# A change to a kernel

A Trainium2 kernel in Tile for eight cores. Each change is traced through the code before it is run; then its result is given, and at the end why.

## The inputs

From the reference program:

~~~python
D_MODEL = 1024
BATCH = 1
SEQ = 1024
DEPTH = 1
DEC_BATCH = 1
DEC_SEQ = 1024
PAST_LEN = 128
HEAD_DIM = 64
A_HEADS = 8
A_KV = 2
B_HEADS = 8
B_KV = 2
A_WIDTH = A_HEADS * HEAD_DIM
B_WIDTH = B_HEADS * HEAD_DIM
WINDOW = 128
BLOCK = 128
N_META = 16
GRID_W = 64
ROPE_THETA = 10000.0
LN_EPS = 1e-5
RMS_EPS = 1e-6
NEG_INF = -1e30
ALPHA = (2.0 * DEPTH) ** 0.25
BETA = (8.0 * DEPTH) ** -0.25
IN_SPLITS = (A_HEADS * HEAD_DIM, A_KV * HEAD_DIM, A_KV * HEAD_DIM, A_WIDTH,
             B_HEADS * HEAD_DIM, B_KV * HEAD_DIM, B_KV * HEAD_DIM, B_WIDTH,
             D_MODEL, D_MODEL)
D_IN = sum(IN_SPLITS)
kernel_name = "hybrid_window_axial_gqa_encoder"
_drawn_inputs = setup_float32
def setup_float32(seed: int = 0) -> dict:
    key = jax.random.key(0)
    ks = jax.random.split(key, 13)
    f32 = jnp.float32
    return {
        "x_prompt": jax.random.normal(ks[0], (BATCH, SEQ, D_MODEL), f32),
        "x_sample": jax.random.normal(ks[1], (DEC_BATCH, DEC_SEQ, D_MODEL), f32),
        "meta_tokens": jax.random.normal(ks[2], (N_META, D_MODEL), f32),
        "w_in": jax.random.normal(ks[3], (DEPTH, D_MODEL, D_IN), f32) * D_MODEL ** -0.5,
        "attn_a_sink": jax.random.normal(ks[4], (DEPTH, A_HEADS), f32) * 0.5,
        "q_norm_b": 1.0 + 0.02 * jax.random.normal(ks[5], (DEPTH, HEAD_DIM), f32),
        "k_norm_b": 1.0 + 0.02 * jax.random.normal(ks[6], (DEPTH, HEAD_DIM), f32),
        "w_branch_a": jax.random.normal(ks[7], (DEPTH, A_WIDTH, D_MODEL), f32) * (A_WIDTH ** -0.5 * BETA),
        "w_branch_b": jax.random.normal(ks[8], (DEPTH, B_WIDTH, D_MODEL), f32) * (B_WIDTH ** -0.5 * BETA),
        "w_out": jax.random.normal(ks[9], (DEPTH, D_MODEL, D_MODEL), f32) * (D_MODEL ** -0.5 * BETA),
        "ln_gain": 1.0 + 0.02 * jax.random.normal(ks[10], (DEPTH, D_MODEL), f32),
        "ln_bias": 0.02 * jax.random.normal(ks[11], (DEPTH, D_MODEL), f32),
    }
def setup_float32(seed=0):
    import zlib
    import numpy as np
    out = dict(_drawn_inputs(seed))
    spreads = {}
    factors = {'meta_tokens': 8.0,
     'w_in': 4.794,
     'attn_a_sink': 8.0,
     'q_norm_b': 8.0,
     'k_norm_b': 8.0,
     'w_branch_a': 5.43,
     'w_branch_b': 8.0,
     'w_out': 4.8,
     'ln_gain': 2.919,
     'ln_bias': 2.83}
    for name, (base, spread) in spreads.items():
        noise = np.random.default_rng([zlib.crc32(name.encode()), seed]).standard_normal(out[name].shape)
        drawn = base * np.exp(spread * noise) if base else spread * noise
        out[name] = __import__('jax').numpy.asarray(drawn.astype(out[name].dtype))
    for name, factor in factors.items():
        out[name] = (out[name] * factor).astype(out[name].dtype)
    return out
def setup_inputs():
    return {k: jnp.asarray(v).astype(jnp.bfloat16) for k, v in setup_float32(0).items()}
~~~

## The kernel

This version passes the check below. Parts that the changes do not touch are left out, as marked.

~~~python
import math
import numpy as np
import concourse.bass as bass
from concourse import mybir
F32 = mybir.dt.float32
F16 = mybir.dt.float16
BF = mybir.dt.bfloat16
OP = mybir.AluOpType
AF = mybir.ActivationFunctionType
AX = mybir.AxisListType
MESH = ("core_a", "core_b", "hbm")
NEG = -1.0e30
ALPHA = 2.0 ** 0.25
def input_shard_spec():
    return {
        "x_prompt": (None, MESH, None),
        "x_sample": (None, MESH, None),
    }
def _rope_tables():
# ... lines 20 to 25 left out
    tab_a = np.concatenate([ca, ca, -sa, sa], axis=1)
# ... lines 27 to 30 left out
    inv_b = theta ** (-np.arange(0, 32, 2, dtype=np.float64) / 32)
    ar, ac = row[:, None] * inv_b[None, :], col[:, None] * inv_b[None, :]
    cb = np.concatenate([np.cos(ar), np.cos(ar), np.cos(ac), np.cos(ac)], axis=1)
    sb = np.concatenate([-np.sin(ar), np.sin(ar), -np.sin(ac), np.sin(ac)], axis=1)
    return np.concatenate([tab_a, cb, sb], axis=1).astype(np.float16)
def _band_masks():
    q = np.arange(128)[:, None]
    k = np.arange(128)[None, :]
    left = np.where(k >= q, 0.0, NEG)
    right = np.where(k <= q, 0.0, NEG)
    out = np.zeros((8, 128, 400), np.float32)
    for r in range(8):
        out[r, :, 0:128] = left if r > 0 else NEG
        out[r, :, 256:384] = right if r < 7 else NEG
    return out.reshape(8 * 128, 400)
def kernel(tc, ins, outs):
    nc = tc.nc
    pe, dve, act, pool, sp = nc.tensor, nc.vector, nc.scalar, nc.gpsimd, nc.sync
    groups = [list(range(8))]
    rope = _rope_tables()
    t_real = nc.inline_tensor(np.ascontiguousarray(rope[16:]), name="rope_real")
    t_meta = nc.inline_tensor(np.ascontiguousarray(rope[:16]), name="rope_meta")
    t_mask = nc.inline_tensor(_band_masks(), name="band_mask")
    t_eye = nc.inline_tensor(np.eye(128, dtype=np.float32), name="eye")
    w_in = ins["w_in"][0].rearrange("(k p) n -> p k n", p=128)
    w_ba = ins["w_branch_a"][0].rearrange("(k p) n -> p k n", p=128)
    w_bb = ins["w_branch_b"][0].rearrange("(k p) n -> p k n", p=128)
    w_o = ins["w_out"][0].rearrange("(k p) n -> p k n", p=128)
    C_KB, C_VB, C_KA, C_VA, C_ALL = 0, 128, 258, 386, 514
# ... lines 60 to 105 stand in the diff
        recv = [cp.tile([128, 8, C_ALL], F16, name=f"recv{s}") for s in range(2)]
# ... lines 107 to 127 stand in the diff
                for s in range(2):
# ... lines 129 to 138 stand in the diff
            t2 = wp.tile([P, H * 64], F16, name=f"rt2_{tag}")
            t2v = t2[:].rearrange("p (h s e) -> p h s e", h=H, s=2)
            c = tab[0:P, 0:64].unsqueeze(1).to_broadcast([P, H, 64])
            dve.tensor_tensor(o, src.rearrange("p (h d) -> p h d", h=H), c, OP.mult)
            for s in range(2):
                sn = tab[0:P, 64 + s * 32:96 + s * 32].unsqueeze(1).to_broadcast([P, H, 32])
                dve.tensor_tensor(t2v[:, :, s, :], i[:, :, 1 - s, :], sn, OP.mult)
            return t2
        def rope_b(out, src, tab, P, H, tag):
            i = src.rearrange("p (h c s e) -> p h c s e", h=H, c=2, s=2)
            t2 = wp.tile([P, H * 64], F16, name=f"rt2_{tag}")
            t2v = t2[:].rearrange("p (h c s e) -> p h c s e", h=H, c=2, s=2)
            c = tab[0:P, 0:64].unsqueeze(1).to_broadcast([P, H, 64])
            dve.tensor_tensor(out.rearrange("p (h d) -> p h d", h=H), src.rearrange("p (h d) -> p h d", h=H), c, OP.mult)
            sv = tab[0:P, 64:128].rearrange("p (c s e) -> p c s e", c=2, s=2)
            for s in range(2):
                sn = sv[:, :, s, :].unsqueeze(1).to_broadcast([P, H, 2, 16])
# ... lines 156 to 168 stand in the diff
        mT = cp.tile([128, 8, 16], BF, name="mT")
        def do_xt(s):
            t = ps_w("xt_ps", BF, 1024)
            for k in range(8):
                pe.transpose(t[:, k * 128:(k + 1) * 128], x[s][:, k * 128:(k + 1) * 128], eyeb[:])
            v = t[:].rearrange("p (k q) -> p k q", k=8)
            dve.tensor_copy(xT[:, 0:4, s * 128:(s + 1) * 128], v[:, 0:4, :])
            act.copy(xT[:, 4:8, s * 128:(s + 1) * 128], v[:, 4:8, :])
        def do_mt():
            tm = ps_w("xt_ps", BF, 1024)
# ... lines 179 to 189 stand in the diff
            act.copy(raw[:], ps.rearrange("p (a b) -> p a b", a=2)[:, :, 0:128])
            kb = wp.tile([P, 128], F16, name=f"kb_{rt_tag}")
            t2 = rope_b(kb[:], raw[:, 1, :], tabs[1], P, 2, f"k{rt_tag}")
            dve.tensor_tensor(kb[:], kb[:], t2[:], OP.add)
            ka = wp.tile([P, 128], F16, name=f"ka_{rt_tag}")
            t2 = rope_a(ka[:], raw[:, 0, :], tabs[0], P, 2, f"k{rt_tag}")
            dve.tensor_tensor(ka[:], ka[:], t2[:], OP.add)
            dve.tensor_tensor(kb[:].rearrange("p (h d) -> p h d", h=2), kb[:].rearrange("p (h d) -> p h d", h=2),
# ... lines 198 to 204 stand in the diff
            act.copy(pack[s][:, C_VA:C_VA + 128], ps[:, 128:256])
            return ka, kb
        def kv_send(s, ka, kb):
            tp = ps_w("kt_ps", F16, 256)
# ... lines 209 to 220 stand in the diff
                r = slice(g * 64, (g + 1) * 64)
                pool.tensor_copy(kaug[s][g][r, 0:1024].rearrange("p (b k) -> p b k", b=8), recv[s][r, :, C_KB:C_KB + 128])
            for i in range(3):
                pool.tensor_copy(band[s][:, i:i + 1, :], recv[s][:, bass.ds((pid + (7 + i)) % 8, 1), C_KA:C_ALL])
        kmT = cp.tile([128, 2, 16], F16, name="kmT")
        bd = cp.tile([64, 2, 4, 64], F16, name="bd")
        def kv_meta():
            ps = ps_w("kv_ps")
            for k in range(8):
                pe.matmul(ps[0:16, :], lhsT=mT[:, k, :], rhs=wkv[:, k, :], start=(k == 0), stop=(k == 7))
            ka, kb = kv_post(ps[0:16, :], 16, (tabm_a, tabm_k), "m")
            act.copy(vm[:, :, :, 0:64], ps[0:16, :].rearrange("p (a b) -> p a b", a=2)[:, :, 128:256]
                     .rearrange("p a (g d) -> p a g d", g=2))
            return ka, kb
        def meta_finish(ka, kb):
            tp = ps_w("kt_ps", F16, 256)
            pe.transpose(tp[:, 0:16], ka[:], eyeh[0:16, 0:16])
            pe.transpose(tp[:, 16:32], kb[:], eyeh[0:16, 0:16])
            dve.tensor_copy(kmT[:], tp[:, 0:32].rearrange("p (a b) -> p a b", a=2))
            for s in range(2):
                for g in range(2):
                    pool.tensor_copy(kaug[s][g][g * 64:(g + 1) * 64, 1024:1040], kmT[g * 64:(g + 1) * 64, 1, :])
            rep = cp.tile([16, 4, 16], F16, name="rep")
            dve.tensor_copy(rep[:], eyeh[0:16, 0:16].unsqueeze(1).to_broadcast([16, 4, 16]))
            bdm = cp.tile([64, 4], F32, name="bdm")
            dve.tensor_reduce(bdm[:], eye[0:64, 0:64].rearrange("p (j m) -> p j m", j=4), axis=AX.X, op=OP.add)
            ps = ps_w("bd_ps")
            for g in range(2):
                pe.matmul(ps[0:64, g * 64:(g + 1) * 64], lhsT=rep[:].rearrange("p j m -> p (j m)"),
                          rhs=vm[:, 0, g, 0:64], start=(g == 0), stop=True, skip_group_check=True)
# ... lines 251 to 258 stand in the diff
            qr = wp.tile([128, 512], F16, name="qr")
            qp = wp.tile([128, 512], F16, name="qp", bufs=3)
            hd = qr[:].rearrange("p (g j d) -> p g j d", g=2, j=4)
            od = qp[:].rearrange("p (j g d) -> p g j d", g=2, j=4)
            if br == 0:
                t2 = rope_a(qr[:], raw[:], tab_a, 128, 8, "q")
                dve.tensor_tensor(qr[:], qr[:], t2[:], OP.add)
                dve.tensor_scalar(od, hd, 0.125, None, OP.mult)
            else:
# ... lines 268 to 275 stand in the diff
            if br == 0:
                act.copy(qTa[s][:].rearrange("p j q -> p (j q)"), tp[:])
            else:
                act.copy(qaug[s][0][0:64, :], tp[0:64, :])
                dve.tensor_copy(qaug[s][1][64:128, :], tp[64:128, :])
        u = [[cp.tile([128, 512], F16, name=f"u{br}{s}") for s in range(2)] for br in range(2)]
        def do_z(br, s):
            ps = ps_w("z_ps")
            w = (wza, wzb)[br]
            for k in range(8):
                pe.matmul(ps[:], lhsT=xT[:, k, s * 128:(s + 1) * 128], rhs=w[:, k, :], start=(k == 0), stop=(k == 7))
                if k == 3:
                    yield
            th = wp.tile([128, 512], BF, name="zth")
            act.activation(th[:], ps[:], AF.Tanh, scale=0.5)
            dve.scalar_tensor_tensor(u[br][s][:], th[:], 1.0, ps[:], OP.add, OP.mult)
            yield
        tg = cp.tile([128, 16, 256], BF, name="tg")
        wg = []
        def do_gates(c):
            ps = ps_w("g_ps")
            for i in range(2):
                w = wg[(c + i) // 4]
                for k in range(8):
                    pe.matmul(ps[:, i * 256:(i + 1) * 256], lhsT=w[:, k, ((c + i) % 4) * 128:((c + i) % 4 + 1) * 128],
                              rhs=xT[:, k, :], start=(k == 0), stop=(k == 7), skip_group_check=True)
                if i == 0:
                    yield
            act.activation(tg[:, c:c + 2, :].rearrange("p c q -> p (c q)"), ps[:], AF.Tanh, scale=0.5)
            yield
        flip = [0]
        def evac(out, in_):
            flip[0] += 1
            if flip[0] % 2:
                dve.tensor_copy(out, in_)
            else:
                act.copy(out, in_)
        yT = [[cp.tile([128, 4, 128], BF, name=f"yT{br}{s}") for s in range(2)] for br in range(2)]
        def y_tr(br, s, y):
            tp = ps_w("yt_ps", BF, 512)
            for c in range(4):
# ... lines 317 to 323 stand in the diff
            sm = wp.tile([128, 8], F32, name="sma")
            first = [True]
            def scores(j):
                Ss = [ps_w("Sa") for g in range(2)]
                for g in range(2):
                    pe.matmul(Ss[g][:, 0:384], lhsT=qTa[s][g * 64:(g + 1) * 64, j, :], rhs=band[s][g * 64:(g + 1) * 64, :, 0:128],
                              start=True, stop=True, skip_group_check=True)
                for g in range(2):
                    pe.matmul(Ss[g][:, 384:400], lhsT=qTa[s][g * 64:(g + 1) * 64, j, :], rhs=kmT[g * 64:(g + 1) * 64, 0, :],
                              start=False, stop=True, skip_group_check=True)
                for g in range(2):
                    h = g * 4 + j
                    dve.tensor_tensor_reduce(out=Ss[g][:, 0:400], in0=Ss[g][:, 0:400], in1=mask[:], scale=-1.0,
                                             scalar=nsink[:, h:h + 1], op0=OP.add, op1=OP.min, accum_out=nm[:, h:h + 1])
                    act.activation(P[:, j, :, g], Ss[g][:, 0:400], AF.Exp, bias=nm[:, h:h + 1], scale=-1.0,
                                   accum_out=sm[:, h:h + 1])
            def trans(j):
                tp = ps_w("pt_ps")
                for b in range(3):
                    pe.transpose(tp[:, b * 128:(b + 1) * 128], P32[:, j, b * 128:(b + 1) * 128], eye[:])
                pt = wp.tile([128, 3, 128, 2], F16, name="pta")
                evac(pt[:].rearrange("p b q g -> p (b q g)").bitcast(F32), tp[:, 0:384])
                return pt
            def pv(j, pt):
                for g in range(2):
                    h = g * 4 + j
                    for b in range(3):
                        pe.matmul(O[:, h * 64:(h + 1) * 64], lhsT=pt[:, b, :, g],
# ... lines 352 to 355 left out
            yield
            scores(1)
            yield
            pts = {}
            for j in range(4):
                pts[j] = trans(j)
                yield
                if j + 2 < 4:
                    scores(j + 2)
                    yield
                if j >= 1:
                    pv(j - 1, pts[j - 1])
                    yield
# ... lines 369 to 371 left out
            dve.tensor_tensor(es[:], nm[:], sinkf[:], OP.add)
            act.activation(es[:], es[:], AF.Exp)
            dve.tensor_tensor(sm[:], sm[:], es[:], OP.add)
# ... lines 375 to 377 left out
            yield
            tp = ps_w("mt_ps", F32, 128)
            pe.transpose(tp[0:64, :], pm[:], eye[:])
            mt = wp.tile([64, 128, 2], F16, name="mt")
            evac(mt[:].bitcast(F32).rearrange("p a b -> p (a b)"), tp[0:64, :])
            yield
            for g in range(2):
                pe.matmul(O[:, g * 256:(g + 1) * 256], lhsT=mt[:, :, g],
                          rhs=bd[:, g, :, :].rearrange("p j d -> p (j d)"),
                          start=False, stop=True, skip_group_check=True)
            y = wp.tile([128, 512], BF, name="y")
            t = wp.tile([128, 512], F16, name="yt")
            dve.tensor_tensor(t[:].rearrange("p (h d) -> p h d", h=8), O[:].rearrange("p (h d) -> p h d", h=8),
                              rc[:].unsqueeze(2).to_broadcast([128, 8, 64]), OP.mult)
            dve.tensor_tensor(y[:], t[:], u[0][s][:], OP.mult)
            yield
            yield
            y_tr(0, s, y)
            yield
        def b_max(s):
            mx = wp.tile([128, 8, 3], F32, name="mxb")
            mss = [ps_w("ms_ps", F32, 64) for g in range(2)]
            for j in range(4):
                for g in range(2):
                    pe.matmul(mss[g][:, j * 16:(j + 1) * 16], lhsT=qaug[s][g][g * 64:(g + 1) * 64, j * 128:(j + 1) * 128],
                              rhs=kmT[g * 64:(g + 1) * 64, 1, :], start=(j == 0), stop=True, skip_group_check=True)
            for g in range(2):
                dve.tensor_reduce(mx[:, g * 4:(g + 1) * 4, 2:3].rearrange("p j o -> p (j o)"),
                                  mss[g][:].rearrange("p (j m) -> p j m", j=4), axis=AX.X, op=OP.max)
            yield
            for j in range(4):
                for half in range(2):
                    Ss = [ps_w("Sb") for g in range(2)]
                    for g in range(2):
                        pe.matmul(Ss[g][:], lhsT=qaug[s][g][g * 64:(g + 1) * 64, j * 128:(j + 1) * 128],
                                  rhs=recv[s][g * 64:(g + 1) * 64, half * 4:(half + 1) * 4, C_KB:C_KB + 128],
                                  start=True, stop=True)
                    for g in range(2):
                        h = g * 4 + j
                        dve.tensor_reduce(mx[:, h, half:half + 1], Ss[g][:], axis=AX.X, op=OP.max)
                    yield
            nv = nmx[s][:].rearrange("p (j c) -> p j c", j=4)
            for g in range(2):
                dve.tensor_reduce(nv[:, :, 64 - 64 * g], mx[:, g * 4:(g + 1) * 4, :], axis=AX.X, op=OP.max, negate=True)
            yield
            ps = ps_w("nm_ps")
            for j in range(4):
                pe.matmul(ps[0:68, j * 128:(j + 1) * 128], lhsT=nmx[s][:, j * 68:(j + 1) * 68], rhs=eyeh[:],
                          start=(j == 0), stop=True, skip_group_check=True)
            dve.tensor_copy(qaug[s][0][64:68, :], ps[64:68, :])
# ... lines 428 to 434 stand in the diff
                for j in range(4):
                    rhs = vm[:, 1, g, :] if b == 8 else recv[s][:, b, C_VB + g * 65:C_VB + (g + 1) * 65]
                    pe.matmul(O[g][:, j * 65:(j + 1) * 65], lhsT=pt[0:n, j * 128:(j + 1) * 128], rhs=rhs,
                              start=(b == 8 and j == 0), stop=True, skip_group_check=True)
            y = wp.tile([128, 512], BF, name="y")
            t = wp.tile([128, 512], F16, name="yt")
            def fin(g):
                v = O[g][:, 0:260].rearrange("p (j c) -> p j c", j=4)
                rc = wp.tile([128, 4], F32, name="rcb")
                dve.reciprocal(rc[:], v[:, :, 64])
                c = slice(g * 256, (g + 1) * 256)
                dve.tensor_tensor(t[:, c].rearrange("p (h d) -> p h d", h=4), v[:, :, 0:64],
                                  rc[:].unsqueeze(2).to_broadcast([128, 4, 64]), OP.mult)
                dve.tensor_tensor(y[:, c], t[:, c], u[1][s][:, c], OP.mult)
# ... lines 449 to 454 stand in the diff
                pt = wp.tile([128, 512], F16, name="ptb", bufs=6)
                act.activation(pt[0:n, :], ps[0:n, :], AF.Exp)
                todo.append((g, b, pt))
                if len(todo) > 3:
                    g_, b_, p_ = todo.pop(0)
                    pv(g_, b_, p_)
                    if b_ == 7:
                        fin(g_)
                yield
            for g_, b_, p_ in todo:
                pv(g_, b_, p_)
                yield
            fin(1)
            yield
            yield
            y_tr(1, s, y)
            yield
        def tail(s):
            mg = wp.tile([128, 8, 128], BF, name="mg")
            for c in range(0, 8, 4):
                us = []
                for br, w in ((0, wba), (1, wbb)):
                    ps = ps_w("u_ps")
                    for i in range(4):
                        for k in range(4):
                            pe.matmul(ps[:, i * 128:(i + 1) * 128], lhsT=w[:, k, (c + i) * 128:(c + i + 1) * 128],
                                      rhs=yT[br][s][:, k, :], start=(k == 0), stop=(k == 3), skip_group_check=True)
                    m = wp.tile([128, 4, 128], BF, name=f"m{br}")
                    dve.scalar_tensor_tensor(m[:], tg[:, br * 8 + c:br * 8 + c + 4, s * 128:(s + 1) * 128], 1.0,
                                             ps[:].rearrange("p (c q) -> p c q", c=4), OP.add, OP.mult)
                    us.append(m)
                    yield
                dve.tensor_tensor(mg[:, c:c + 4, :], us[0][:], us[1][:], OP.add)
            v = wp.tile([128, 1024], F32, name="v", bufs=1)
            st = wp.tile([128, 2, 6], F32, name="st")
            for n in range(2):
                ps = ps_w("o_ps")
                for k in range(8):
                    pe.matmul(ps[:], lhsT=mg[:, k, :], rhs=wo[n][:, k, :], start=(k == 0), stop=(k == 7))
                    if k == 3:
                        yield
                dve.scalar_tensor_tensor(v[:, n * 512:(n + 1) * 512], x[s][:, n * 512:(n + 1) * 512], 4.0 * ALPHA, ps[:], OP.mult, OP.add)
                dve.bn_stats(st[:, n, :], v[:, n * 512:(n + 1) * 512])
                yield
            mv = wp.tile([128, 2], F32, name="mv")
            dve.bn_aggr(mv[:], st[:].rearrange("p a b -> p (a b)"))
            ve = wp.tile([128, 1], F32, name="ve")
            dve.tensor_scalar(ve[:], mv[:, 1:2], 16.0e-5, None, OP.add)
            rs = wp.tile([128, 1], F32, name="lrs")
            pool.tensor_tensor(rs[:], ve[:], mhalf[:, 0:1], OP.pow)
            o = wp.tile([128, 2, 512], BF, name="o", bufs=1)
            og = [cp.tile([128, 8, 512], BF, name=f"og{s}{n}", tag="wt", bufs=9) for n in range(2)]
            with tc.collective(replica_groups=groups, shared_outs=[og[0][:], og[1][:]], sems=2) as cc:
                for n in range(2):
                    c = slice(n * 512, (n + 1) * 512)
                    dve.scalar_tensor_tensor(v[:, c], v[:, c], mv[:, 0:1], lng[:, 0, c], OP.subtract, OP.mult)
                    dve.scalar_tensor_tensor(o[:, n, :], v[:, c], rs[:, 0:1], lng[:, 1, c], OP.mult, OP.add)
                    inc = cc.remote_dma_broadcast_einops(og[n][:], o[:, n, :], remote_sem=cc.sems[n], repeat="R p c -> S p R c")
                    cc.wait_inc(cc.sems[n], inc, acquire=[og[n][:]])
# ... lines 514 to 587 stand in the diff
~~~

## The check

Each version is built for the chip and then run in the instruction-level simulator with its race detector on. The run must end, and the outputs must be finite and agree with the reference within bounds. A version can fail by a data race, a semaphore race, a deadlock, NaN or inf, wrong values, a read of memory that it has not written, or a refusal by the build. The simulator fills memory that was never written with NaN and refuses most reads of bytes that still belong to an earlier tile. Tile gives a tile its slot at its first write; tiles of one tag take their slots in the order in which the code first writes them, while other ready work may be reordered; a deadlock over slots is found when the kernel is built.

## Change 1, to the kernel above

~~~diff
--- before.py
+++ after.py
@@ -60,46 +60,45 @@
     with tc.sbuf_pool(name="const", bufs=1) as cp, \
             tc.sbuf_pool(name="work", bufs=2) as wp, \
             tc.psum_pool(name="ps", bufs=1) as pp:
+        E = mybir.EngineType
+        order = tc.manual_schedule(engines={E.PE, E.Pool, E.SP, E.DVE, E.Activation})
+        order.__enter__()
+        SYNC = mybir.DependencyInfo(mybir.DependencyClass.Sync, mybir.DependencyReason.DATA)
+        warm = cp.tile([128, 512], BF, name="warm")
+        dve.memset(warm[:], 0.0)
         x = [cp.tile([128, 1024], BF, name=f"x{s}") for s in range(2)]
-        sp.dma_start(out=x[0][:], in_=ins["x_prompt"][0])
         eye = cp.tile([128, 128], F32, name="eye_sb")
         act.dma_start(out=eye[:], in_=t_eye[:, :])
-        pid_a = act.partition_id()
+        sp.dma_start(out=x[0][:], in_=ins["x_prompt"][0])
         pid = pool.partition_id()
+        act.dma_start(out=x[1][:], in_=ins["x_sample"][0])
         wkv = cp.tile([128, 8, 512], BF, name="wkv", tag="wt", bufs=9)
         for i in range(2):
-            sp.dma_start(out=wkv[:, i * 4:(i + 1) * 4, 0:256], in_=w_in[:, i * 4:(i + 1) * 4, 512:768])
-            sp.dma_start(out=wkv[:, i * 4:(i + 1) * 4, 256:512], in_=w_in[:, i * 4:(i + 1) * 4, 1792:2048])
-            if i == 0:
-                act.dma_start(out=x[1][:], in_=ins["x_sample"][0])
+            for c, n0 in ((0, 512), (256, 1792)):
+                sp.dma_start(out=wkv[:, i * 4:(i + 1) * 4, c:c + 256], in_=w_in[:, i * 4:(i + 1) * 4, n0:n0 + 256])
         rt = cp.tile([128, 256], F16, name="rt")
-        act.dma_start(out=rt[:], in_=t_real[bass.ds(pid_a * 128, 128), :])
+        pool.dma_start(out=rt[:], in_=t_real[bass.ds(pid * 128, 128), :])
         gains = cp.tile([128, 2, 64], BF, name="gains")
+        act.dma_start(out=gains[:, 1, :], in_=ins["k_norm_b"][0].partition_broadcast(128))
         act.dma_start(out=gains[:, 0, :], in_=ins["q_norm_b"][0].partition_broadcast(128))
-        act.dma_start(out=gains[:, 1, :], in_=ins["k_norm_b"][0].partition_broadcast(128))
         xm = cp.tile([16, 1024], BF, name="xm")
         act.dma_start(out=xm[:], in_=ins["meta_tokens"][:, :])
         rtm = cp.tile([16, 256], F16, name="rtm")
-        act.dma_start(out=rtm[:], in_=t_meta[:, :])
+        pool.dma_start(out=rtm[:], in_=t_meta[:, :])
         def wtile(name, src, k, n, after=None):
             t = cp.tile([128, k, n], BF, name=name, tag="wt", bufs=9)
             d = sp.dma_start(out=t[:], in_=src)
             if after is not None:
                 tc.add_manual_dep(d.ins, after.ins.name, SYNC, reason="weights behind the exchange")
             return t
-        SYNC = mybir.DependencyInfo(mybir.DependencyClass.Sync, mybir.DependencyReason.DATA)
         wqb = wtile("wqb", w_in[:, :, 1280:1792], 8, 512)
         wqa = wtile("wqa", w_in[:, :, 0:512], 8, 512)
         sink = cp.tile([128, 8], BF, name="sink")
-        act.dma_start(out=sink[:], in_=ins["attn_a_sink"][0].partition_broadcast(128))
+        sp.dma_start(out=sink[:], in_=ins["attn_a_sink"][0].partition_broadcast(128))
         mask = cp.tile([128, 400], F32, name="mask")
-        act.dma_start(out=mask[:], in_=t_mask[bass.ds(pid_a * 128, 128), :])
-        wzb = wtile("wzb", w_in[:, :, 2048:2560], 8, 512)
-        wza = wtile("wza", w_in[:, :, 768:1280], 8, 512)
+        pool.dma_start(out=mask[:], in_=t_mask[bass.ds(pid * 128, 128), :])
         eyeb = cp.tile([128, 128], BF, name="eyeb")
-        dve.tensor_copy(eyeb[:], eye[:])
         eyeh = cp.tile([128, 128], F16, name="eyeh")
-        dve.tensor_copy(eyeh[:], eye[:])
         mhalf = cp.tile([128, 8], F32, name="mhalf")
         dve.memset(mhalf[:], -0.5)
         pack = [cp.tile([128, C_ALL], F16, name=f"pack{s}") for s in range(2)]
@@ -107,21 +106,23 @@
         kaug = [[cp.tile([128, 1040], F16, name=f"kaug{s}{g}") for g in range(2)] for s in range(2)]
         qaug = [[cp.tile([128, 512], F16, name=f"qaug{s}{g}") for g in range(2)] for s in range(2)]
         nmx = [cp.tile([128, 276], F16, name=f"nmx{s}") for s in range(2)]
-        for s in range(2):
-            for g in range(2):
-                pool.memset(pack[s][:, C_VB + g * 65 + 64:C_VB + g * 65 + 65], 1.0)
-            pool.memset(kaug[s][0][64:68, :], 1.0)
-            pool.memset(kaug[s][1][0:64, :], 0.0)
-            pool.memset(kaug[s][1][0:4, :], 1.0)
-            pool.memset(qaug[s][1][0:64, :], 0.0)
-            pool.memset(nmx[s][:], 0.0)
         vm = cp.tile([16, 2, 2, 65], F16, name="vm")
-        pool.memset(vm[:], 1.0)
+        scr = cp.tile([128, 1], F32, name="scr")
+        def set_constants():
+            for s in range(2):
+                for g in range(2):
+                    dve.memset(pack[s][:, C_VB + g * 65 + 64:C_VB + g * 65 + 65], 1.0)
+                dve.memset(kaug[s][0][64:68, :], 1.0)
+                dve.memset(kaug[s][1][0:64, :], 0.0)
+                dve.memset(kaug[s][1][0:4, :], 1.0)
+                dve.memset(qaug[s][1][0:64, :], 0.0)
+                dve.memset(nmx[s][:], 0.0)
+            dve.memset(vm[:], 1.0)
         def swap_b(ap):
             return ap.rearrange("p (c s e) -> p c s e", c=2, s=2)
-        def make_tables(src, P, name):
+        def make_tables(src, P, name, which=(1, 0)):
             out = [src[0:P, 0:128]]
-            for g in range(2):
+            for g in which:
                 tb = cp.tile([P, 128], F16, name=f"tb{g}_{name}")
                 pool.tensor_tensor(tb[:, 0:64], src[0:P, 128:192], gains[0:P, g, :], OP.mult)
                 gs, ss, ds_ = (swap_b(a) for a in (gains[0:P, g, :], src[0:P, 192:256], tb[:, 64:128]))
@@ -129,10 +130,8 @@
                     pool.tensor_tensor(ds_[:, :, s, :], ss[:, :, s, :], gs[:, :, 1 - s, :], OP.mult)
                 out.append(tb)
             return out
-        tab_a, tab_q, tab_k = make_tables(rt, 128, "r")
-        tabm_a, _, tabm_k = make_tables(rtm, 16, "m")
         def ps_w(name, dt=F32, n=512):
-            return pp.tile([128, n], dt, name=name, tag="w", bufs=6)
+            return pp.tile([128, n], dt, name=name, tag="w", bufs=5)
         def rope_a(out, src, tab, P, H, tag):
             o = out.rearrange("p (h d) -> p h d", h=H)
             i = src.rearrange("p (h s e) -> p h s e", h=H, s=2)
@@ -156,13 +155,13 @@
                 dve.tensor_tensor(t2v[:, :, :, s, :], i[:, :, :, 1 - s, :], sn, OP.mult)
             return t2
         def rstd_of(ps, P, H, extra_scale, tag):
+            f = 1.0 / (64.0 * extra_scale * extra_scale)
             sq = wp.tile([P, H * 64], BF, name=f"sq_{tag}")
-            act.activation(sq[:], ps, AF.Square)
+            act.activation(sq[:], ps, AF.Square, scale=f ** 0.5)
             ss = wp.tile([P, H], F32, name=f"ss_{tag}")
             dve.tensor_reduce(ss[:], sq[:].rearrange("p (h d) -> p h d", h=H), axis=AX.X, op=OP.add)
-            f = 1.0 / (64.0 * extra_scale * extra_scale)
-            dve.tensor_scalar(ss[:], ss[:], f, 1e-6 * 64.0 * f, OP.mult, OP.add)
             rs = wp.tile([P, H], F32, name=f"rs_{tag}")
+            dve.tensor_scalar(ss[:], ss[:], 1e-6 * 64.0 * f, None, OP.add)
             pool.tensor_tensor(rs[:], ss[:], mhalf[0:P, 0:H], OP.pow)
             return rs
         xT = cp.tile([128, 8, 256], BF, name="xT")
@@ -179,11 +178,9 @@
             for k in range(8):
                 pe.transpose(tm[:, k * 16:(k + 1) * 16], xm[:, k * 128:(k + 1) * 128], eyeb[0:16, 0:16])
             dve.tensor_copy(mT[:], tm[:, 0:128].rearrange("p (k q) -> p k q", k=8))
-        def proj(s, w, name):
-            ps = ps_w(name)
-            for k in range(8):
+        def proj(ps, s, w, ks=range(8)):
+            for k in ks:
                 pe.matmul(ps[:], lhsT=xT[:, k, s * 128:(s + 1) * 128], rhs=w[:, k, :], start=(k == 0), stop=(k == 7))
-            return ps
         def kv_post(ps, P, tabs, rt_tag):
             rs = rstd_of(ps[:, 256:384], P, 2, 1.0, f"k{rt_tag}")
             raw = wp.tile([P, 2, 128], F16, name=f"kraw_{rt_tag}")
@@ -198,7 +195,8 @@
                               rs[:].unsqueeze(2).to_broadcast([P, 2, 64]), OP.mult)
             return ka, kb
         def kv_real(s):
-            ps = proj(s, wkv, "kv_ps")
+            ps = ps_w("kv_ps")
+            proj(ps, s, wkv)
             ka, kb = kv_post(ps[:], 128, (tab_a, tab_k), "r")
             act.copy(pack[s][:, C_VB:C_VB + 130].rearrange("p (g d) -> p g d", g=2)[:, :, 0:64],
                      ps[:, 384:512].rearrange("p (g d) -> p g d", g=2))
@@ -209,12 +207,12 @@
             pe.transpose(tp[:, 0:128], kb[:], eyeh[:])
             pe.transpose(tp[:, 128:256], ka[:], eyeh[:])
             dve.tensor_copy(pack[s][:, C_KB:C_KB + 128], tp[:, 0:128])
-            last = dve.tensor_copy(pack[s][:, C_KA:C_KA + 128], tp[:, 128:256])
+            dve.tensor_copy(pack[s][:, C_KA:C_KA + 128], tp[:, 128:256])
             with tc.collective(replica_groups=groups, shared_outs=[recv[s][:]], sems=1) as cc:
                 (r_,) = cc.sems
                 inc = cc.remote_dma_broadcast_einops(recv[s][:], pack[s][:], remote_sem=r_, repeat="R p c -> S p R c")
                 cc.wait_inc(r_, inc, acquire=[recv[s][:]])
-            return last
+            return pool.memset(scr[:], 0.0)
         band = [cp.tile([128, 3, 256], F16, name=f"band{s}") for s in range(2)]
         def unpack(s):
             for g in range(2):
@@ -251,8 +249,11 @@
             for j in range(4):
                 dve.tensor_scalar(bd[:, :, j, :], ps[0:64, 0:128].rearrange("p (g d) -> p g d", g=2), bdm[:, j:j + 1], None, OP.mult)
         qTa = [cp.tile([128, 4, 128], F16, name=f"qTa{s}") for s in range(2)]
-        def q_proj(br, s):
-            ps = proj(s, (wqa, wqb)[br], "q_ps")
+        def q_proj(br, s, out):
+            ps = ps_w("q_ps")
+            proj(ps, s, (wqa, wqb)[br], range(0, 4))
+            yield
+            proj(ps, s, (wqa, wqb)[br], range(4, 8))
             rs = rstd_of(ps[:], 128, 8, 0.125, "q") if br else None
             raw = wp.tile([128, 512], F16, name="qraw")
             act.copy(raw[:], ps[:])
@@ -268,8 +269,10 @@
                 t2 = rope_b(qr[:], raw[:], tab_q, 128, 8, "q")
                 dve.tensor_tensor(qr[:], qr[:], t2[:], OP.add)
                 dve.tensor_tensor(od, hd, rs[:].rearrange("p (g j) -> p g j", g=2).unsqueeze(3).to_broadcast([128, 2, 4, 64]), OP.mult)
-            return qp
-        def q_tr(br, s, qp):
+            out[br, s] = qp
+            yield
+        def q_tr(br, s):
+            qp = qps[br, s]
             tp = ps_w("qt_ps", F16, 512)
             for j in range(4):
                 pe.transpose(tp[:, j * 128:(j + 1) * 128], qp[:, j * 128:(j + 1) * 128], eyeh[:])
@@ -317,7 +320,7 @@
                 pe.transpose(tp[:, c * 128:(c + 1) * 128], y[:, c * 128:(c + 1) * 128], eyeb[:])
             evac(yT[br][s][:].rearrange("p c q -> p (c q)"), tp[:])
         def attn_a(s):
-            O = pp.tile([128, 512], F32, name="O", tag="O", bufs=2)
+            O = pp.tile([128, 512], F32, name="O", tag="O", bufs=3)
             P = wp.tile([128, 4, 400, 2], F16, name="Pa", bufs=1)
             P32 = P[:].rearrange("p j c g -> p (j c g)").bitcast(F32).rearrange("p (j c) -> p j c", j=4)
             nm = wp.tile([128, 8], F32, name="nma")
@@ -428,7 +431,7 @@
             act.copy(qaug[s][1][0:4, :], ps[0:4, :])
             yield
         def b_pv(s):
-            O = [pp.tile([128, 512], F32, name="O", tag="O", bufs=2) for g in range(2)]
+            O = [pp.tile([128, 512], F32, name="O", tag="O", bufs=3)]
             todo = []
             def pv(g, b, pt):
                 n = 16 if b == 8 else 128
@@ -449,6 +452,8 @@
             units = [(g, b) for g in range(2) for b in (8, 0, 1, 2, 3, 4, 5, 6, 7)]
             for i, (g, b) in enumerate(units):
                 n = 16 if b == 8 else 128
+                if i == 9:
+                    O.append(pp.tile([128, 512], F32, name="O", tag="O", bufs=3))
                 r = slice(0, 68) if g == 0 else slice(0, 128)
                 ps = ps_w("St")
                 pe.matmul(ps[0:n, :], lhsT=kaug[s][g][r, b * 128:b * 128 + n], rhs=qaug[s][g][r, :], start=True, stop=True)
@@ -514,74 +519,76 @@
             for n in range(2):
                 sp.dma_start(out=outs[s][0].rearrange("(r p) c -> p r c", r=8)[:, :, n * 512:(n + 1) * 512], in_=og[n][:])
             yield
-        E = mybir.EngineType
-        fill = []
-        def filler(n=1):
-            while n > 0 and fill:
+        def mix(*parts):
+            live = [[0, n, g] for g, n in parts]
+            while live:
+                p = min(live, key=lambda e: e[0] / e[1])
+                p[0] += 1
                 try:
-                    next(fill[0])
-                    n -= 1
+                    next(p[2])
                 except StopIteration:
-                    fill.pop(0)
-        def run(gen, per=1, every=1):
-            for i, _ in enumerate(gen):
-                if i % every == 0:
-                    filler(per)
-        def drain():
-            while fill:
-                filler()
-        with tc.manual_schedule(engines={E.PE, E.Pool, E.SP}):
-            do_xt(0)
-            k0 = kv_real(0)
-            do_xt(1)
-            k1 = kv_real(1)
-            qb0 = q_proj(1, 0)
-            kv_send(0, *k0)
-            qa0 = q_proj(0, 0)
-            last = kv_send(1, *k1)
-            for i in range(4):
-                wg.append(wtile(f"wg{i}", w_in[:, :, 2560 + i * 512:2560 + (i + 1) * 512], 8, 512, last))
-            wba = wtile("wba", w_ba, 4, 1024, last)
-            wbb = wtile("wbb", w_bb, 4, 1024, last)
-            wo = [wtile(f"wo{i}", w_o[:, :, i * 512:(i + 1) * 512], 8, 512, last) for i in range(2)]
-            lng = cp.tile([128, 2, 1024], BF, name="lng")
-            sp.dma_start(out=lng[:, 0, :], in_=ins["ln_gain"][0].partition_broadcast(128))
-            sp.dma_start(out=lng[:, 1, :], in_=ins["ln_bias"][0].partition_broadcast(128))
-            nsink = cp.tile([128, 8], F32, name="nsink")
-            dve.tensor_scalar(nsink[:], sink[:], -1.0, None, OP.mult)
-            sinkf = cp.tile([128, 8], F32, name="sinkf")
-            dve.tensor_copy(sinkf[:], sink[:])
-            q_tr(1, 0, qb0)
-            do_mt()
-            km = kv_meta()
-            qb1 = q_proj(1, 1)
-            q_tr(0, 0, qa0)
-            meta_finish(*km)
-            qa1 = q_proj(0, 1)
-            q_tr(1, 1, qb1)
-            unpack(0)
-            fill.extend([do_z(1, 0), do_z(0, 0), do_z(1, 1), do_z(0, 1)])
-            filler(2)
-            q_tr(0, 1, qa1)
-            fill.extend([do_gates(c) for c in range(0, 16, 2)])
-            run(b_max(0), 2)
-            unpack(1)
-            def zip_run(a, b, per, fper):
-                done = [False, False]
-                gens = [a, b]
-                while not all(done):
-                    for k in range(2):
-                        for _ in range(per[k]):
-                            if not done[k]:
-                                try:
-                                    next(gens[k])
-                                except StopIteration:
-                                    done[k] = True
-                    filler(fper)
-            zip_run(b_pv(0), attn_a(0), (2, 1), 0)
-            fill.append(tail(0))
-            run(b_max(1), 2)
-            zip_run(b_pv(1), attn_a(1), (2, 1), 1)
-            drain()
-            for _ in tail(1):
+                    live.remove(p)
+        def seq(*gens):
+            for g in gens:
+                yield from g
+        def done(*gens):
+            for _ in seq(*gens):
                 pass
+        qps = {}
+        dps = ps_w("warm_ps")
+        for i in range(7):
+            pe.matmul(dps[:], lhsT=warm[:, 0:128], rhs=warm[:], start=True, stop=True)
+        eyeb = cp.tile([128, 128], BF, name="eyeb")
+        dve.tensor_copy(eyeb[:], eye[:])
+        dve.tensor_copy(eyeh[:], eye[:])
+        do_xt(0)
+        do_xt(1)
+        tab_a, tab_k, tab_q = make_tables(rt, 128, "r")
+        set_constants()
+        k0 = kv_real(0)
+        k1 = kv_real(1)
+        qb0 = q_proj(1, 0, qps)
+        next(qb0)
+        kv_send(0, *k0)
+        done(qb0)
+        qb1 = q_proj(1, 1, qps)
+        next(qb1)
+        sent = kv_send(1, *k1)
+        wzb = wtile("wzb", w_in[:, :, 2048:2560], 8, 512, sent)
+        wza = wtile("wza", w_in[:, :, 768:1280], 8, 512, sent)
+        for i in range(4):
+            wg.append(wtile(f"wg{i}", w_in[:, :, 2560 + i * 512:2560 + (i + 1) * 512], 8, 512, sent))
+        wba = wtile("wba", w_ba, 4, 1024, sent)
+        wbb = wtile("wbb", w_bb, 4, 1024, sent)
+        wo = [wtile(f"wo{i}", w_o[:, :, i * 512:(i + 1) * 512], 8, 512, sent) for i in range(2)]
+        lng = cp.tile([128, 2, 1024], BF, name="lng")
+        sp.dma_start(out=lng[:, 0, :], in_=ins["ln_gain"][0].partition_broadcast(128))
+        sp.dma_start(out=lng[:, 1, :], in_=ins["ln_bias"][0].partition_broadcast(128))
+        tabm_a, tabm_k = make_tables(rtm, 16, "m", (1,))
+        done(qb1)
+        q_tr(1, 0)
+        do_mt()
+        qa0 = q_proj(0, 0, qps)
+        next(qa0)
+        km = kv_meta()
+        done(qa0)
+        q_tr(1, 1)
+        qa1 = q_proj(0, 1, qps)
+        next(qa1)
+        meta_finish(*km)
+        nsink = cp.tile([128, 8], F32, name="nsink")
+        dve.tensor_scalar(nsink[:], sink[:], -1.0, None, OP.mult)
+        sinkf = cp.tile([128, 8], F32, name="sinkf")
+        dve.tensor_copy(sinkf[:], sink[:])
+        done(qa1)
+        unpack(0)
+        q_tr(0, 0)
+        gates = [do_gates(c) for c in range(0, 16, 2)]
+        mix((b_max(0), 11), (seq(do_z(1, 0), do_z(0, 0), do_z(1, 1), do_z(0, 1)), 8))
+        q_tr(0, 1)
+        unpack(1)
+        mix((b_pv(0), 24), (b_max(1), 11), (seq(*gates[0:2]), 4))
+        mix((b_pv(1), 24), (attn_a(0), 16), (seq(*gates[2:5]), 6))
+        mix((attn_a(1), 16), (seq(*gates[5:8], tail(0)), 15))
+        done(tail(1))
+        order.__exit__(None, None, None)
~~~

### Trace

1. Hunks in order:
- Prologue: all five engines enter `manual_schedule` by `order.__enter__()`. `warm` is new. `rt`, `rtm` and `mask` loads move to the Pool queue, `sink` to SP. `pid_a` goes. `wzb` and `wza` are loaded later, and the `eyeb`/`eyeh` copies move.
- Constants: the memsets move from Pool to DVE in `set_constants()`; `scr` is new.
- `make_tables` gets `which`; PSUM tag `w` goes from 6 to 5 bufs.
- `rstd_of` folds f into the Square scale.
- `proj` takes a tile and a k range. `kv_send` returns a Pool memset.
- `q_proj` becomes a generator that fills `qps`, and `q_tr` reads that dict.
- Tag `O` goes from 2 to 3 bufs, and `b_pv` takes its second O at `i == 9`.
- The driver is rewritten with `mix`, `seq` and `done`; a second `eyeb` tile appears.

2. Does any removed name survive? `pid_a` was read by the `rt` and `mask` loads, and both now use `pid = pool.partition_id()` on Pool, its own engine. `unpack` already used `pid`. `SYNC` is now defined above `wtile`. `E`, `qps`, `wg` and the tables are bound before the calls that read them. These are F16 and F32 copies without a cast, legal from any DMA queue.

3. `eyeb` is created twice under the same name, so the same tag with one buffer. Does the second wait for the first for ever? The first has no write and no read: the prologue's `dve.tensor_copy(eyeb[:], eye[:])` is deleted. A slot is given at the first write, so the first holds none. The closures (`do_xt`, `do_mt`, `y_tr`) look the name up when called, after the rebinding and after the copy. `eyeh` is written just before `do_xt(0)`, and its first reader is `kv_send`.

4. Table order: `which=(1, 0)` gives [src, tb1, tb0], unpacked as `tab_a, tab_k, tab_q`. Index 1 of `gains` is `k_norm_b`, so `tab_k` is right. For meta, `(1,)` gives two items, unpacked into two names. `tabm_k` is bound before `kv_meta()`.

5. Constants on DVE: do the bytes come before their readers and in the right order? `set_constants()` precedes `kv_real`, so the ones columns of `pack` exist before `kv_send`. `kaug[s][1][0:64]` gets 0, then rows 0:4 get 1, in trace order on one tile, whose overlapping writes Tile orders. `vm` is set to 1.0 before `kv_meta` writes its 0:64 part. `nmx` and `qaug[s][1]` are zeroed before `b_max`. Rows 68:128 of `kaug[s][0]` stay unwritten, but `r = slice(0, 68)` for g=0 does not read them.

6. `rstd_of`: Square with scale f**0.5 yields f·x². After the sum, `1e-6 * 64.0 * f` is added, and the old form was f·sum + 1e-6·64·f. For q, f = 1/(64·0.015625) = 1; for k, f = 1/64. Both equal the former values, apart from bf16 rounding of `sq`, which keeps the same relative size.

7. PSUM space: 5 + 3 = 8 banks of 2 KiB, the whole of PSUM as the Trainium skill's PSUM page gives it. `warm_ps` takes one `w` slot, is written by seven matmuls with `start=True` and never read. Its bank is released after them, and a later tile's first matmul has `start=True` or is a transpose.

8. Does in-order issue on every engine close a slot cycle in `w`? That would need a first write on PE to wait for a tile whose last access is traced later. Tiles held across a yield: q_ps (one), z_ps (one), g_ps (one). With `qb0` open, `kv_send(0)` adds kt_ps: two. With `qa1` open, `meta_finish` adds kt_ps and bd_ps: three at most. In the first mix z_ps plus a pair of Sb is three. In the second, g_ps plus the Sb pair is three, as St is consumed by the Exp in its own step. In the third, g_ps plus two Sa is three. In the fourth, g_ps or o_ps plus two Sa is three. Five suffice.

9. Tag `O`: `b_pv(0)` writes O[0] from i=3 on, when the list first exceeds three. Unit (0,7) is i=8 and is popped at i=11, so `fin(0)` runs there. Unit (1,8) is i=9, popped at i=12, and the append at i=9 has made O[1]. `fin(1)` follows the leftover loop. In the third mix `b_pv(1)` holds O[0] and O[1] and `attn_a(0)` one: three at most, and `b_pv(0)` has drained. `attn_a(1)` comes after that mix. The lines of `attn_a` around its first `pv` are left out.

10. SBUF work tags: `qp` has 3. Writes go qb0, qb1, `q_tr(1,0)` reads, qa0, `q_tr(1,1)` reads, qa1, then `q_tr(0,0)` and `q_tr(0,1)`. At most two or three are live. `ka_r`/`kb_r` hold k0 and k1 in two slots. `y` and `yt` are shared by `b_pv(1)` and `attn_a(0)`: two each, two slots. `pta`: trans(j) is traced, then pv(j-1), so two live. `ptb` has at most 4 of 6. `Pa`, `v` and `o` have one slot each, but no two users overlap in a mix.

11. Tag `wt`, 9 slots: wkv, wqb, wqa, wzb, wza, wg0 to wg3 fill them. wba waits for one released, at the earliest wqb after `qb1` or wkv after `kv_meta`. SP blocks there, but neither needs a later SP load: `sink` and `wqa` were issued before. wo1 may wait for `do_z`, whose `wzb` and `wza` precede it. `lng` then follows, in time for the tails. The four og tiles come after gates and z: slots of wza and the wg tiles are free by then.

12. `sent`: does the manual Sync dependency close a cycle? wzb waits for the second `scr` memset on Pool, behind `kv_send(1)`. That needs k1, x, wkv and qb0's `pow`, none behind wzb. All cores run the same order, so even a Pool that waits out the exchange there waits on peers at the same point. `scr` is written only.

13. Data order in the mixes: `b_max(0)` comes before `b_pv(0)`, `b_max(1)` finishes in mix two before `b_pv(1)`. `q_tr(0,1)` precedes `attn_a(1)`. All four `do_z` end in mix one. `tail(0)` sits after gates 5:8 in one `seq`, with both yT of s=0 complete. `tail(1)` is last. Band and kaug for s=1 come from `unpack(1)` before mix two.

14. In `do_gates`, the second group's start clears the bank's bits after the first group is complete, so no partial sum is lost. Split `q_proj` keeps its own tile, so no other start falls in its bank between k=3 and k=4.

15. The riskiest new access is PSUM under five `w` slots with generators interleaved on strictly ordered engines. It is closed by the `Ss`, `St` and transpose tiles being consumed in the step that writes them. The double `eyeb` and the left-out lines of `attn_a` leave a small doubt. The forecast is a pass.

Verdict before the run: it passes the check (chance of passing: 83 in 100).

### Result

The version passed the check.

## Why change 1 passed

A near version read memory that it had not written, or went out of bounds:

~~~text
concourse.bass_interp.WorkerFailure: Worker process crashed during simulation: 1 (exit code 1), 2 (exit code 1), 3 (exit code 1), 4 (exit code 1), 5 (exit code 1), 6 (exit code 1), 7 (exit code 1), 8 (exit code 1)
Worker 1 raised RuntimeError: Attempt to read data for sbuf tensor tg_169 (id: 49) accessed memory that's uninitialized
(The other workers' errors are in this exception's `raised`, and on stderr.)
~~~

From that version to this one:

~~~diff
--- before.py
+++ after.py
@@ -588,7 +588,7 @@
         q_tr(0, 1)
         unpack(1)
-        mix((b_pv(0), 24), (b_max(1), 11), (seq(*gates[0:1]), 2))
-        mix((b_pv(1), 24), (attn_a(0), 16), (seq(*gates[1:3]), 4))
-        mix((attn_a(1), 16), (seq(*gates[3:8]), 10), (tail(0), 9))
+        mix((b_pv(0), 24), (b_max(1), 11), (seq(*gates[0:2]), 4))
+        mix((b_pv(1), 24), (attn_a(0), 16), (seq(*gates[2:5]), 6))
+        mix((attn_a(1), 16), (seq(*gates[5:8], tail(0)), 15))
         done(tail(1))
         order.__exit__(None, None, None)
~~~

The easiest break is `tail(0)` reading `tg` chunks that no gate has written. Its first advance reads `tg[:, br * 8 + c:br * 8 + c + 4, ...]` with br=0, c=0: chunks 0 to 3. Its second, br=1, reads chunks 8 to 11, which `do_gates(8)` and `do_gates(10)`, that is `gates[4]` and `gates[5]`, write.

In this version `gates[0:5]` end in the two earlier mixes, and `seq(*gates[5:8], tail(0))` exhausts the last three (6 yields) before the 9 of `tail(0)`: 15, the weight given.

The near version ran `(seq(*gates[3:8]), 10)` and `(tail(0), 9)` as separate parts. After one advance each, the ratios are 1/16, 1/10 and 1/9, so a second round follows in the same order. When `tail(0)` makes its second advance, the gates have made two, and only `gates[3]` (chunks 6 and 7) is complete. Chunks 8 to 11 are read before any write is traced. The message names `tg_169`; only `tail` reads `tg`, and this is its first read of chunks not yet written.

The rule comes from the code, confirmed by the message: `mix` orders by ratio, not by data, and a read traced before its write has no write to wait for. Within one `mix`, `seq` guarantees the order.

The trace in hindsight. The forecast was right. Step 13 decided it: "`tail(0)` sits after gates 5:8 in one `seq`", though it did not name `tg`, and step 15 put the main risk in the PSUM slots instead. Step 8's list of tiles held across a yield leaves out `o_ps`, which its count for the fourth mix includes. The recounts hold: 5 + 3 = 8 banks; f = 1 and 1/64; unit i=8 popped at i=11; nine `wt` tiles before `wba`. Two counts are loose upper bounds: in step 8 `kt_ps` is read before `bd_ps` is written, so two `w` tiles are live there; in step 9 O[0] is finished at i=11, before O[1]'s first write at i=12. The pass settles, for the simulator, the doubts about the double `eyeb` and the left-out start of `attn_a`, on which step 9 rested. Chip behaviour: not run.

To carry over. When generators are interleaved by step ratios, list for each read the chunks it takes and count the writer's advances by then; a consumer that needs all of a producer's chunks belongs behind it, in one sequence or in a later `mix`, not beside it.
